# A change to a kernel

A Trainium2 kernel in raw Bass. Each change is traced through the code before it is run; then its result is given, and at the end why.

## The inputs

From the reference program:

~~~python
D_MODEL = 1024
BATCH = 1
SEQ = 256
DEPTH = 1
MIX_WIDTH = D_MODEL
N_MLSTM_HEADS = 4
MLSTM_HEAD_DIM = 128
MLSTM_WIDTH = N_MLSTM_HEADS * MLSTM_HEAD_DIM
N_SB_HEADS = 8
SB_HEAD_DIM = 64
SB_WIDTH = N_SB_HEADS * SB_HEAD_DIM
CONV_WIDTH = 4
MLSTM_CHUNK = 128
SB_BLOCK = 128
PROJ_WIDTH = 4 * MLSTM_WIDTH + 2 * N_MLSTM_HEADS + 3 * SB_WIDTH
PROJ_SPLITS = (2 * MLSTM_WIDTH, 3 * MLSTM_WIDTH, 4 * MLSTM_WIDTH,
               4 * MLSTM_WIDTH + N_MLSTM_HEADS, 4 * MLSTM_WIDTH + 2 * N_MLSTM_HEADS)
MEM_TOKENS = 256
N_XATTN_HEADS = 4
XATTN_HEAD_DIM = D_MODEL // N_XATTN_HEADS
PEER_HEADS = 8
PEER_N_KEYS = 128
PEER_N_EXPERTS = PEER_N_KEYS * PEER_N_KEYS
PEER_TOPK = 16
PEER_QUERY_DIM = 256
PEER_HALF = PEER_QUERY_DIM // 2
PEER_CHUNK = 128
EPS = 1e-6
DEPTH_2 = 2
N_META = 16
D_CONV = 512
CONV_A_WIDTH = 3
DN_HEADS = 4
DN_HEAD_DIM = 128
DN_DIM = DN_HEADS * DN_HEAD_DIM
DN_CONV_WIDTH = 4
DN_CHUNK = 64
D_MIX = D_CONV + DN_DIM
SWA_HEADS = 16
SWA_KV_HEADS = 4
def setup_inputs(seed=0):
    out = dict(first_inputs(seed))
    for name, value in second_inputs(seed + 1).items():
        if name != "x":
            out[name + "_2"] = value
    return out
def setup_inputs(seed=0):
    import zlib
    import numpy as np
    out = dict(_drawn_inputs(seed))
    spreads = {}
    factors = {'conv_b': 2.932,
     'igate_b': 64.0,
     'mlstm_norm_g': 3.519,
     'sb_norm_g': 3.438,
     'xattn_norm_g': 8.0,
     'mem_norm_g': 8.0,
     'ffn_norm_g': 7.608,
     'dn_norm_w_2': 3.315,
     'swa_q_norm_w_2': 8.0,
     'swa_k_norm_w_2': 8.0,
     'swa_sinks_2': 8.0}
    for name, (base, spread) in spreads.items():
        noise = np.random.default_rng([zlib.crc32(name.encode()), seed]).standard_normal(out[name].shape)
        drawn = base * np.exp(spread * noise) if base else spread * noise
        out[name] = __import__('jax').numpy.asarray(drawn.astype(out[name].dtype))
    for name, factor in factors.items():
        out[name] = (out[name] * factor).astype(out[name].dtype)
    return out
~~~

## The kernel

This version passes the check below. Parts that the changes do not touch are left out, as marked.

~~~python
from contextlib import ExitStack
import numpy as np
import concourse.bass as bass
from concourse import mybir
F32 = mybir.dt.float32
F32R = mybir.dt.float32r
U32 = mybir.dt.uint32
ALU = mybir.AluOpType
ACT = mybir.ActivationFunctionType
AX = mybir.AxisListType
P = 128
T1 = 256
T2 = 272
D = 1024
NC = 8
EPS = 1e-6
# ... lines 17 to 19 left out
SLOTW = 2048
# ... lines 21 to 23 left out
VEC = [("mix_g", 8), ("xat_g", 8), ("mem_g", 8), ("ffn_g", 8), ("fin_g", 8), ("conv_w", 32), ("conv_b", 8),
# ... lines 25 to 31 left out
    at, out = 0, {}
# ... lines 33 to 36 left out
VCOL, NVEC = columns(VEC)
# ... lines 38 to 46 left out
PLACE = {key: n for n, key in enumerate(ORDER)}
SHAPE = {name: (kc, f) for name, _, kc, f in STREAM}
N_PQ = PLACE[("pq", 0)]
N_L2 = PLACE[("w_in2", 0)]
N_ALL = len(ORDER)
STAGES = ["mix1", "xat", "peer", "fin", "mix2", "ffn0", "swa", "ffn1"]
# ... lines 53 to 60 left out
class Lane:
# ... lines 62 to 65 left out
    def stage(self, name):
        self.sem, self.name, self.n = self.sems[name], name, 0
    def up(self, *key):
        assert self.marks.get(key, (self.sem,))[0] is self.sem
        self.n += 1
        self.marks[key] = (self.sem, self.n)
        self.ends[self.name] = (self.sem, self.n)
        return self.sem, 1
    def at(self, *key):
        return self.marks[key] if self.final else self.marks.get(key, (self.sem, 0))
    def now(self):
        return self.sem, self.n
    def end(self, name):
        return self.ends.get(name, (self.sem, 0)) if self.final else (self.sem, 0)
    def wait_ge(self, sem, value):
        if value and self.passed.get(sem.name, 0) < value:
            self.passed[sem.name] = value
            self.e.wait_ge(sem, value)
def rounds(items, steps, depth, apart):
    live, todo, n, out = [], list(items), -1, []
# ... lines 86 to 91 left out
        out.append([(it, s) for it, s in live])
# ... lines 93 to 103 left out
def build(nc, d):
    top = ExitStack()
    with top:
        def sbuf(ctx, name, shape, dt=F32):
            return ctx.enter_context(nc.sbuf_tensor(name, shape, dt))
        def sem(name):
            return top.enter_context(nc.semaphore(name))
        T = Lane({s: sem(f"tensor_{s}") for s in STAGES})
        V = Lane({s: sem(f"vector_{s}") for s in STAGES})
        A = Lane({s: sem(f"scalar_{s}") for s in STAGES})
        G = Lane({s: sem(f"gpsimd_{s}") for s in STAGES})
        S = Lane({})
        con = sbuf(top, "con", [P, NCON])
        vec = sbuf(top, "vec", [P, NVEC])
        gates1 = sbuf(top, "gates1", [P, 8, 8])
        gates2 = sbuf(top, "gates2", [P, 8, 8])
        xT = sbuf(top, "xT", [P, NC, T2])
        XR = xT[:, :, 16:T2]
        sqT = sbuf(top, "sqT", [P, NC, T2])
        rsb = sbuf(top, "rsb", [P, T2])
# ... lines 124 to 131 stand in the diff
        mid = top.enter_context(ExitStack())
# ... lines 133 to 139 stand in the diff
            ks = sbuf(ph, "ks", [P, 4, T1])
            vs = sbuf(ph, "vs", [P, 2, 512])
            pre = sbuf(ph, "pre", [P, 2, 3 + T1])
            cacc = sbuf(ph, "cacc", [P, 2, T1])
# ... lines 144 to 151 stand in the diff
            oT = sbuf(ph, "oT", [P, 8, T1])
            eb = [sbuf(ph, f"eb{i}", [P, T1]) for i in range(8)]
            pT = [sbuf(ph, f"pT{i}", [P, 2, T1]) for i in range(4)]
            xst = sbuf(ph, "st", [P, 8, 4])
        mid.close()
# ... lines 157 to 162 stand in the diff
            htok = sbuf(ph, "htok", [P, 2, D])
            idx = sbuf(ph, "idx", [P, 2, P], U32)
# ... lines 165 to 177 stand in the diff
            best = sbuf(ph, "best", [P, 16])
            pos = sbuf(ph, "pos", [P, 16], U32)
            pij = sbuf(ph, "pij", [P, 2, 16], U32)
            pf = sbuf(ph, "pf", [P, 2, 16])
            eid = sbuf(ph, "eid", [P, 2, 16])
            sm = sbuf(ph, "sm", [P, 2])
# ... lines 184 to 190 stand in the diff
            qkv = sbuf(ph, "qkv", [P, 12, T2])
            pre2 = sbuf(ph, "pre2", [P, 2, 3 + T2])
# ... lines 193 to 232 left out
        s_meta, s_mem, s_sub, s_selb = sem("meta_loaded"), sem("mem_loaded"), sem("sub_loaded"), sem("selb_loaded")
# ... lines 234 to 236 left out
        s_w = [sem(f"v{i}_gathered") for i in range(NV_)]
        def C(name, lo=0, hi=None):
            at, n = CCOL[name]
            return con[:, at + lo:at + (n if hi is None else hi)]
        def vcol(name, i, np_=P):
            at, _ = VCOL[name]
            return vec[0:np_, at + i:at + i + 1]
        ident = C("ident")
        eps = C("eps")
# ... lines 246 to 249 left out
        def mm(out, pairs, start=True, stop=True):
            for k, pr in enumerate(pairs):
                ins = T.e.matmul(pr[2] if len(pr) > 2 else out, pr[0], pr[1], start=(start and k == 0),
                                 stop=(stop and k == len(pairs) - 1), skip_group_check=True)
            return ins
# ... lines 255 to 258 left out
        def act(out, in_, func, bias=0.0, scale=1.0, accum=None):
            if accum is None:
                return A.e.activation(out, in_, func, bias=bias, scale=scale)
            return A.e.activation(out, in_, func, bias=bias, scale=scale, accum_out=accum)
        def stt(out, a, s, b, op0, op1):
            return V.e.scalar_tensor_tensor(out=out, in0=a, scalar=s, in1=b, op0=op0, op1=op1)
        def ts(out, a, s1, op0, s2=None, op1=None):
            if op1 is None:
                return V.e.tensor_scalar(out, a, s1, None, op0)
            return V.e.tensor_scalar(out, a, s1, s2, op0, op1)
# ... lines 269 to 271 left out
        def loaded(n):
            return s_slab[n % NSLOT], 16 * (n // NSLOT + 1)
# ... lines 274 to 280 stand in the diff
            kc, f = SHAPE[name]
            return [wbuf(n)[:, q, 0:kc * f].rearrange("p (c f) -> p c f", c=kc) for q in range(2)]
        def split_scalar(n):
            w = slab(n)
            A.wait_ge(*loaded(n))
            if wuser(n) is not None:
                A.wait_ge(*T.at("slab", wuser(n)))
            copyA(wbuf(n)[:, 0, 0:w.shape[1]], w).then_inc(*A.up("whi", n))
        def split_vector(n):
            w, b = slab(n), wbuf(n)
            wd = w.shape[1]
            V.wait_ge(*A.at("whi", n))
            V.e.tensor_tensor(b[:, 1, 0:wd], w, b[:, 0, 0:wd].bitcast(F32), ALU.subtract).then_inc(*V.up("wlo", n))
        def split_tensor(n):
            T.wait_ge(*V.at("wlo", n))
        def ahead(n, split):
            if n < N_PQ:
                split(n + 1)
            elif n < N_L2:
                if n > N_PQ:
                    split(n)
            else:
                for m in ((n + 1, n + 2) if n == N_L2 else (n + 2,)):
                    if m < N_ALL:
                        split(m)
# ... lines 306 to 351 left out
        def gain_scalar(key, src, g, width, hi, c):
            act(hi[:, c, 0:width], src[:, c, 0:width], ACT.Copy, scale=vcol(g, c)).then_inc(*A.up(key, "hi", c))
        def square_scalar(key, src, width, c, sq=sqT):
            act(sq[:, c, 0:width], src[:, c, 0:width], ACT.Square).then_inc(*A.up(key, "sq", c))
        def root_scalar(key, width, bank, rs=rsb):
            A.wait_ge(*T.at(key, "sum"))
            act(rs[:, 0:width], bank[:, 0:width], ACT.Sqrt, bias=eps).then_inc(*A.up(key, "root"))
        def gain_vector(key, src, g, width, split, c):
            hi, lo = split
            V.wait_ge(*A.at(key, "hi", c))
            stt(lo[:, c, 0:width], src[:, c, 0:width], vcol(g, c), hi[:, c, 0:width].bitcast(F32),
                ALU.mult, ALU.subtract).then_inc(*V.up(key, "lo", c))
        def norm_of_vector(key, width, rs=rsb):
            V.wait_ge(*A.at(key, "root"))
            V.e.reciprocal(rs[:, 0:width], rs[:, 0:width]).then_inc(*V.up(key, "rs"))
            V.wait_ge(*V.now())
# ... lines 368 to 371 left out
        def squares_gpsimd(key, width, sq=sqT):
            G.wait_ge(*A.at(key, "sq", 0))
            for c in range(1, NC):
                G.wait_ge(*A.at(key, "sq", c))
                if c > 1:
                    G.wait_ge(*G.now())
                G.e.tensor_tensor(sq[:, 0, 0:width], sq[:, 0, 0:width], sq[:, c, 0:width], ALU.add).then_inc(*G.up(key, "acc"))
        def sum_tensor(key, width, bank, sq=sqT):
            T.wait_ge(*G.at(key, "acc"))
            mm(bank[:, 0:width], [(C("o1024"), sq[:, 0, 0:width])]).then_inc(*T.up(key, "sum"))
        def columns_tensor(key, blocks, bank, rs=rsb):
# ... lines 383 to 386 left out
        def scaled_vector(to, bank, key, width, rs=rsb, np_=P):
# ... lines 388 to 746 left out
        def mix1_scalar():
# ... lines 748 to 774 left out
            for i in (4, 5):
# ... lines 776 to 780 left out
                for j in range(2):
                    A.wait_ge(*T.at("pj", "w_in", i, j))
                    act(vtok[:, j, (i - 4) * 256:(i - 4) * 256 + 256], pbank("w_in", i, j)[:, 0:256], ACT.Copy,
                        scale=rcol[:, j:j + 1]).then_inc(*A.up("ev", "w_in", i, j))
# ... lines 785 to 792 left out
            for x in MIX:
# ... lines 794 to 799 left out
                if i > 11:
                    A.wait_ge(*T.at("pj", name, i, j))
                    act(vs[:, j, (i - 12) * 256:(i - 12) * 256 + 256], pbank(name, i, j)[:, 0:256], ACT.Copy,
                        scale=rcol[:, j:j + 1]).then_inc(*A.up("ev", name, i, j))
            A.wait_ge(*V.at("nm", "col"))
            for x in STK:
# ... lines 806 to 811 left out
                if i > 3:
                    A.wait_ge(*T.at("pj", name, i, j))
                    act(vtm[:, j, (i - 4) * 256:(i - 4) * 256 + 256], pbank(name, i, j)[:, 0:256], ACT.Copy,
                        scale=rcol[:, 2 + j:3 + j]).then_inc(*A.up("ev", name, i, j))
# ... lines 816 to 912 left out
        def stage_wait(q, name):
            for other in (T, V, A, G):
                q.wait_ge(*other.end(name))
# ... lines 916 to 941 left out
        def residual2_vector(c):
            gain_vector("np", XR, "ffn_g", T1, HP, c)
            ts(sqT[:, c, 0:T1], XR[:, c, :], vcol("ffn_g", c), ALU.mult).then_inc(*V.up("np", "xg"))
        def residual2_scalar(c):
            A.wait_ge(*V.at("ev", "wo", c // 2, c % 2))
            gain_scalar("np", XR, "ffn_g", T1, HP[0], c)
            square_scalar("np", XR, T1, c, HSQ)
        def xat_scalar():
            A.stage("xat")
# ... lines 951 to 957 stand in the diff
                    root_scalar("nx", T1, B[2])
# ... lines 959 to 964 left out
            for i in range(4):
                ahead(PLACE["wo", i], split_scalar)
# ... lines 967 to 971 left out
        def xat_gpsimd():
# ... lines 973 to 979 stand in the diff
            return [("choose", n, h, s) for s in range(19)]
        def peer_plan():
            out = scores_of(0) + [("tokens",)]
            out += [x for x in woven([[x] for x in choice_of(0, 0)], scores_of(1), 2)]
            todo = []
            for h in range(1, 7):
                todo += scores_of(h + 1) + choice_of(0, h)
            todo += choice_of(0, 7)
# ... lines 988 to 990 left out
            def pump(steps):
                for x in todo[:steps]:
                    out.append(x)
                    taken.add(x)
                del todo[:steps]
            for q in range(2 * P + LAG):
                if q < 2 * P:
                    n, e_ = divmod(q, P)
                    while ("choose", n, e_ // 16, 18) not in taken:
# ... lines 1000 to 1007 stand in the diff
        PEER = peer_plan()
        def cand_jobs(n, h):
            return [(sv_[:, q, :], si[:, q, :], sc[:, n, 2 * h + q, :], s2[:, q, 0:P]) for q in range(2)]
        def final_jobs():
            return [(best[:, :], pos[:, :], cand[:, :], s2[:, 0, :])]
        def before_choice(n, h):
            return (n, h - 1) if h else (n - 1, 7)
        def choose_vector(n, h, s):
            key = ("ch", n, h)
            pv, pi = pf[:, :, :], pij[:, :, :]
            if s in (0, 6):
                if s == 0:
                    V.wait_ge(*A.at("sc", n, h))
                else:
                    V.wait_ge(*V.at(*key, "cand"))
# ... lines 1023 to 1048 left out
                V.e.tensor_tensor(cand[:, :].rearrange("p (i j) -> p i j", i=16), a, b_, ALU.add).then_inc(*V.up(*key, "cand"))
# ... lines 1050 to 1055 left out
            elif s < 18:
                side, k = divmod(s - 12, 3)
                o3 = oneh[:, side, :].rearrange("p (k i) -> p k i", k=16)
                if k == 0:
                    V.wait_ge(*V.at(*key, "pf"))
                    V.e.tensor_tensor(o3, C("iota").unsqueeze(1).to_broadcast([P, 16, 16]),
                                      pf[:, side, :].unsqueeze(2).to_broadcast([P, 16, 16]), ALU.is_equal).then_inc(*V.up(*key, "hit", side))
                elif k == 1:
                    V.wait_ge(*V.at(*key, "hit", side))
                    V.e.tensor_tensor(o3, o3, sif[:, side, :].unsqueeze(1).to_broadcast([P, 16, 16]), ALU.mult).then_inc(*V.up(*key, "pick", side))
# ... lines 1066 to 1068 left out
            else:
                g = gat[:, n, h, :]
                V.wait_ge(*V.at(*key, "eid", 1))
                stt(eid[:, 0, :], eid[:, 0, :], 128.0, eid[:, 1, :], ALU.mult, ALU.add).then_inc(*V.up(*key, "expert"))
                V.wait_ge(*V.now())
                V.e.tensor_copy(idx[:, n, 16 * h:16 * h + 16], eid[:, 0, :]).then_inc(*V.up("idx", n, h))
                V.wait_ge(*A.at("gexp", n, h))
                V.e.reciprocal(sm[:, 1:2], sm[:, 0:1]).then_inc(*V.up(*key, "rsum"))
# ... lines 1077 to 1085 stand in the diff
                    if j == 0:
                        ahead(N_PQ + h, split_vector)
                    if j < 2:
                        V.wait_ge(*T.at("pj", "pq", h, j))
                        if h > 1:
                            V.wait_ge(*T.at("sc", h - 2))
                        scaled_vector(qpb[h % 2][:, j, :], pbank("pq", h, j)[:, 0:T1], "np", T1).then_inc(*V.up("ev", "pq", h, j))
# ... lines 1093 to 1096 left out
                elif x[0] == "u":
                    q = x[1]
                    n, e_ = divmod(q, P)
                    V.wait_ge(s_u[q % NU], 16 * (q // NU + 1))
# ... lines 1101 to 1127 stand in the diff
                if x[0] == "scores" and x[2] < 2:
                    if x[2] == 0:
                        ahead(N_PQ + x[1], split_scalar)
                elif x[0] == "scores":
                    h = x[1]
                    A.wait_ge(*T.at("sc", h))
                    for n in range(2):
                        copyA(sc[:, n, 2 * h:2 * h + 2, :].rearrange("p a b -> p (a b)"),
                              B[2 + h % 2][:, n * 256:n * 256 + 256]).then_inc(*A.up("sc", n, h))
                elif x[0] == "tokens":
                    A.wait_ge(*V.at("np", "col"))
                    for n in range(2):
                        for half in range(2):
                            A.wait_ge(*T.at("htok", n, half))
                            act(htok[:, n, half * 512:half * 512 + 512], B[4 + 2 * n + half][:, :], ACT.Copy,
                                scale=rcol[:, n:n + 1]).then_inc(*A.up("htok", n, half))
                elif x[0] == "choose" and x[3] == 10:
                    _, n, h, _ = x
                    g = gat[:, n, h, :]
                    A.wait_ge(*V.at("ch", n, h, "gap"))
# ... lines 1148 to 1162 stand in the diff
        def peer_gpsimd():
            stage_wait(G, "xat")
            G.stage("peer")
            for x in PEER:
                if x[0] in ("u", "v"):
                    q = x[1]
                    n, e_ = divmod(q, P)
# ... lines 1170 to 1176 stand in the diff
            T.stage("peer")
            def h_ready(c):
                T.wait_ge(*V.at("np", "lo", c))
            for x in PEER:
                if x[0] == "scores" and x[2] < 2:
                    proj("pq", x[1], x[2], HP, T1, h_ready)
                    if x[1:] == (0, 0):
                        stage_wait(T, "xat")
                        sum_tensor("np", T1, B[2], HSQ)
                elif x[0] == "scores":
                    h = x[1]
                    b = B[2 + h % 2]
                    T.wait_ge(s_sub, 16)
                    T.wait_ge(*V.at("ev", "pq", h, 1))
                    if h > 1:
                        T.wait_ge(*A.at("sc", 1, h - 2))
                        if h == 2:
                            T.wait_ge(*V.at("np", "col"))
                    elif h == 0:
                        T.wait_ge(*A.at("np", "root"))
                    for n in range(2):
# ... lines 1198 to 1203 stand in the diff
                    columns_tensor("np", TB, B[2])
                    for n in range(2):
                        for half in range(2):
                            for q in range(4):
                                ins = tr(B[4 + 2 * n + half][:, q * P:q * P + P], sqT[:, 4 * half + q, n * P:n * P + P], P)
                            ins.then_inc(*T.up("htok", n, half))
# ... lines 1210 to 1221 stand in the diff
                            if n:
                                T.wait_ge(*V.at("peer_x", 0, half))
                            else:
                                T.wait_ge(*V.at("ev", "pq", 7, half))
                            for r in range(4):
                                c = 4 * half + r
# ... lines 1228 to 1274 stand in the diff
            out = rounds([("unit", 0), ("unit", 1)], 9, 2, 1)
# ... lines 1276 to 1281 stand in the diff
                if todo:
                    live.append([todo.pop(0), 0])
                out.append([("chunk", ci, s) for ci, s in live])
# ... lines 1285 to 1287 left out
            out.append([("qe", 0, 0)])
# ... lines 1289 to 1296 left out
        LV = C("lvl").rearrange("p (l i) -> p l i", l=7)
# ... lines 1298 to 1300 left out
        def heads(bank, ln, n=None):
            n = n or ln
# ... lines 1303 to 1324 stand in the diff
            for x in MIX2:
                if x[0] == "pj":
                    proj(x[1], x[2], x[3], HH, T2, an_ready)
# ... lines 1328 to 1338 left out
        def delta_tensor(what, h, s):
            if what == "unit":
                q, sq = h, (bbt, kbe)[h]
# ... lines 1342 to 1404 left out
        def delta_scalar(what, h, s):
            if what == "unit":
                q, base, sq = h, (0, 4)[h], (bbt, kbe)[h]
# ... lines 1408 to 1431 left out
            def at(b, h):
                return b[0:ln, h * ln:h * ln + ln]
# ... lines 1434 to 1634 left out
        def side2_vector(i, j):
# ... lines 1636 to 1644 left out
            else:
# ... lines 1646 to 1652 left out
                elif part == 1:
# ... lines 1654 to 1656 left out
                    ts(cva[:, k, :], ain[:, k, 2:2 + T2], vcol("conv_a", 3 * c + 2), ALU.mult).then_inc(*V.up("ca0", c))
                    V.wait_ge(*V.now())
                    causal3_vector("ca", cva[:, k, :], ain[:, k, :], "conv_a", c)
                    V.e.tensor_tensor(cva[:, k, :], cva[:, k, :], rsb[:, :], ALU.mult).then_inc(*V.up("cas", c))
                else:
                    V.wait_ge(*V.at("cas", c))
                    V.wait_ge(*T.at("an0", "sum"))
                    V.e.tensor_tensor(sqT[:, c, :], b, cva[:, k, :], ALU.mult).then_inc(*V.up("ev", "w_in2", i, j))
                    V.marks["mix2", c] = V.now()
        def side2_scalar(i, j):
            if j == 0:
                ahead(N_L2 + i, split_scalar)
            if i < 6:
                z = sqT[:, 4 + 2 * (i - 4) + j, :]
                A.wait_ge(*V.at("ev", "w_in2", i, j))
                act(z, z, ACT.Silu).then_inc(*A.up("z", 2 * (i - 4) + j))
            elif i < 8:
                conv2_scalar(i, j)
# ... lines 1675 to 1682 stand in the diff
                V.e.memset(pre2[:, i, 0:3], 0.0).then_inc(*V.up("pad2", i))
            for j in range(2):
                conv2_vector(0, j)
            V.wait_ge(*T.at("gates2", 1))
            scaled_vector(be, B[6][0:4, 0:T2], "an0", T2, np_=4).then_inc(*V.up("be_raw"))
            scaled_vector(tmp2, B[7][0:4, 0:T2], "an0", T2, np_=4).then_inc(*V.up("dt_raw"))
            V.wait_ge(*V.now())
            ts(tmp2, tmp2, vcol("dtb", 0, 4), ALU.add).then_inc(*V.up("dtb"))
            V.wait_ge(*V.now())
            stt(gg, tmp2, -1.0, tmp2, ALU.mult, ALU.max).then_inc(*V.up("dabs"))
# ... lines 1693 to 1696 left out
            stt(sp_, tmp2, 0.0, gg, ALU.max, ALU.add).then_inc(*V.up("dsp"))
            V.wait_ge(*V.now())
            V.wait_ge(*A.at("alog"))
            ts(gg, sp_, ea4, ALU.mult, s2=-1.0, op1=ALU.mult).then_inc(*V.up("gg"))
            V.wait_ge(*V.now())
            for ci, (s, ln) in enumerate(CHUNKS):
                V.e.tensor_tensor_scan(bd[:, s:s + ln], C("one272")[0:4, 0:ln], gg[:, s:s + ln], 0.0, ALU.mult, ALU.add).then_inc(*V.up("decay", ci))
# ... lines 1704 to 1711 left out
            for x in MIX2:
                if x[0] == "pj":
                    side2_vector(x[2], x[3])
                elif x[0] == "chunk":
# ... lines 1716 to 1721 stand in the diff
                V.wait_ge(*A.at("m2hi", c))
                V.e.tensor_tensor(HH[1][:, c, :], sqT[:, c, :], HH[0][:, c, :].bitcast(F32), ALU.subtract).then_inc(*V.up("m2lo", c))
            for i in range(4):
                ahead(PLACE["w_out2", i], split_vector)
                for j in range(2):
                    add_x_vector("w_out2", i, j, T2)
                if i:
                    for c in (2 * i - 2, 2 * i - 1):
# ... lines 1730 to 1735 stand in the diff
        def mix2_scalar():
            A.stage("mix2")
# ... lines 1738 to 1742 left out
            act(gg, gg, ACT.Exp, scale=-1.0).then_inc(*A.up("dexp"))
            A.wait_ge(*A.now())
            act(gg, gg, ACT.Ln, bias=1.0).then_inc(*A.up("dln"))
            act(ea4, vcol("alog", 0, 4), ACT.Exp).then_inc(*A.up("alog"))
# ... lines 1747 to 2155 left out
        def swa_vector():
# ... lines 2157 to 2160 left out
            for x in SWA:
# ... lines 2162 to 2170 left out
                elif x[0] == "rcp":
                    rows_ = scaled_parts(x[1])[2]
# ... lines 2173 to 2198 left out
        def swa_scalar():
# ... lines 2200 to 2202 left out
            for x in SWA:
# ... lines 2204 to 2207 left out
                if x[0] == "pj" and x[1] == "sv":
# ... lines 2209 to 2212 left out
                    act(vt2[0:ln, n, i * 256:i * 256 + 256], pbank("sv", i, n)[0:ln, 0:256], ACT.Copy,
                        scale=rcol[0:ln, n:n + 1]).then_inc(*A.up("ev", "sv", i, n))
# ... lines 2215 to 2221 left out
                elif x[0] == "root":
                    _, bank, rows_, _, scale, _ = scaled_parts(x[1])
# ... lines 2224 to 2285 left out
        def gpsimd_program(e, final):
            G.begin(e, final)
# ... lines 2288 to 2294 stand in the diff
            G.stage("swa")
            squares_gpsimd("fn1", T2)
        for program in (tensor_program, vector_program, scalar_program, gpsimd_program):
            program(Dry(), False)
        block = top.enter_context(nc.Block())
# ... lines 2300 to 2314 left out
def constants():
    c = np.zeros((P, NCON), np.float32)
    def put(name, a):
        at, n = CCOL[name]
# ... lines 2319 to 2348 left out
    sq = np.zeros((P, 8, 16))
# ... lines 2350 to 2358 left out
def kernel(**inputs):
# ... lines 2360 to 2368 left out
    vec = np.zeros((P, NVEC), np.float32)
    def put(name, x):
        at, n = VCOL[name]
# ... lines 2372 to 2402 left out
        return np.repeat(x.reshape(D, 4, 1, 64), 2, axis=2).reshape(D, 512)
# ... lines 2404 to 2426 left out
~~~

## The check

Each version is built for the chip and then run in the instruction-level simulator with its race detector on. The run must end, and the outputs must be finite and agree with the reference within bounds. A version can fail by a data race, a semaphore race, a deadlock, NaN or inf, wrong values, a read of memory that it has not written, or a refusal by the build. The simulator fills memory that was never written with NaN and refuses most reads of bytes that still belong to an earlier tile.

## Change 1, to the kernel above

~~~diff
--- before.py
+++ after.py
@@ -124,8 +124,13 @@
         rcol = sbuf(top, "rcol", [P, 8])
         slabs = sbuf(top, "slabs", [P, NSLOT, SLOTW])
         B = [top.enter_context(nc.psum_tensor(f"bank{i}", [P, 512], F32)) for i in range(8)]
+        gfa = sbuf(top, "gfa", [P, 9])
+        WP = sbuf(top, "wp", [P, 2, SLOTW], F32R)
         zero = top.enter_context(ExitStack())
-        WP = sbuf(zero, "wp", [P, 2, SLOTW], F32R)
+        MM = [sbuf(zero, f"mm{q}", [P, NC, T1], F32R) for q in range(2)]
+        sc = sbuf(zero, "sc", [P, 2, 16, P])
+        memT, qk = (sc[:, i, :, :].rearrange("p (c x) b -> p c (x b)", x=2) for i in range(2))
+        HP = MM
         first = top.enter_context(ExitStack())
         WF = [WP, sbuf(first, "wf1", [P, 2, SLOTW], F32R)]
         H1 = [sbuf(first, f"h1{q}", [P, NC, T1], F32R) for q in range(2)]
@@ -133,7 +138,6 @@
         kTm = sbuf(mid, "kTm", [P, 8, T1])
         vtm = sbuf(mid, "vtm", [P, 2, D])
         with ExitStack() as ph:
-            qk = sbuf(ph, "qk", [P, 8, T1])
             vtok = sbuf(ph, "vtok", [P, 2, 512])
             og = sbuf(ph, "og", [P, 4, T1])
             qs = sbuf(ph, "qs", [P, 4, T1])
@@ -144,8 +148,6 @@
             rows = sbuf(ph, "rows", [4, 8, T1])
             ccol = sbuf(ph, "ccol", [P, 2, 4])
             t384 = [sbuf(ph, f"t384_{i}", [P, 384]) for i in range(8)]
-            memT = sbuf(ph, "memT", [P, 8, T1])
-            MM = [sbuf(ph, f"mm{q}", [P, NC, T1], F32R) for q in range(2)]
         mixed = qk
         with ExitStack() as ph:
             qT = sbuf(ph, "qT", [P, 8, T1])
@@ -157,6 +159,10 @@
         first.close()
         NU, NV_, GRP, LAG = 8, 6, 8, 12
         with ExitStack() as ph:
+            qpb = [sbuf(ph, f"qp{i}", [P, 2, T1]) for i in range(2)]
+            s2 = sbuf(ph, "s2", [P, 2, 256])
+            cand = sbuf(ph, "cand", [P, 256])
+            oneh = sbuf(ph, "oneh", [P, 2, 256])
             ur = [sbuf(ph, f"ur{i}", [P, D]) for i in range(NU)]
             vr = [sbuf(ph, f"vr{i}", [P, D]) for i in range(NV_)]
             dg = [sbuf(ph, f"dg{i}", [P, P]) for i in range(8)]
@@ -165,13 +171,7 @@
             gat = sbuf(ph, "gat", [P, 2, 8, 16])
             dots = sbuf(ph, "dots", [P, 2, P])
             acts = sbuf(ph, "acts", [P, 2, P])
-            qpb = [sbuf(ph, f"qp{i}", [P, 2, T1]) for i in range(2)]
-            s2 = sbuf(ph, "s2", [P, 2, 256])
-            cand = sbuf(ph, "cand", [P, 256])
-            oneh = sbuf(ph, "oneh", [P, 2, 256])
-            HP = [sbuf(ph, f"h1p{q}", [P, NC, T1], F32R) for q in range(2)]
             sub = sbuf(ph, "sub", [P, 16, P])
-            sc = sbuf(ph, "sc", [P, 2, 16, P])
             sv_ = sbuf(ph, "sv_", [P, 2, 16])
             si = sbuf(ph, "si", [P, 2, 16], U32)
             sif = sbuf(ph, "sif", [P, 2, 16])
@@ -184,7 +184,7 @@
         zero.close()
         ytok = sqT[:, :, :].rearrange("p c t -> p (c t)")
         HH = [sbuf(top, f"hh{q}", [P, NC, T2], F32R) for q in range(2)]
-        WHL = [sbuf(top, f"whl{i}", [P, 2, SLOTW], F32R) for i in range(3)]
+        WHL = [WP] + [sbuf(top, f"whl{i}", [P, 2, SLOTW], F32R) for i in (1, 2)]
         with ExitStack() as ph:
             ain = sbuf(ph, "ain", [P, 2, 2 + T2])
             cva = sbuf(ph, "cva", [P, 2, T2])
@@ -274,7 +274,7 @@
         def wbuf(n):
             return WF[n % 2] if n < N_PQ else WP if n < N_L2 else WHL[(n - N_L2) % 3]
         def wuser(n):
-            ring, lo = (2, 0) if n <= N_PQ else (1, N_PQ) if n < N_L2 else (3, N_L2)
+            ring, lo = (2, 0) if n <= N_PQ else (1, N_PQ) if n <= N_L2 else (3, N_L2)
             return n - ring if n - ring >= lo else None
         def weights(n):
             name = ORDER[n][0]
@@ -951,7 +951,6 @@
             residual_scalar(NC - 2)
             residual_scalar(NC - 1)
             stage_wait(A, "mix1")
-            A.e.dma_start(sub[:, :, :], d["subT"][:, :, :]).then_inc(s_sub, 16)
             for i in range(4):
                 ahead(PLACE["wq", i], split_scalar)
                 if i == 0:
@@ -973,7 +972,18 @@
             G.stage("xat")
             squares_gpsimd("nx", T1)
             squares_gpsimd("np", T1, HSQ)
-        HSQ = sc[:, 0, :, :].rearrange("p (c x) b -> p c (x b)", x=2)
+        HSQ = memT
+        EARLY = 2 * P - 40
+        BY_VECTOR = [2 * P - 1 - 2 * i for i in range(6)]
+        GROUPS = [[(a, a + GRP) for a in range(0, P, GRP)],
+                  [(a, a + GRP) for a in range(0, P - 16, GRP)] + [(112, 116), (116, 120)] + [(a, a + 2) for a in range(120, P, 2)]]
+        STARTS = {n * P + b - 1: n * P + a for n in range(2) for a, b in GROUPS[n]}
+        GROUP_OF = {n * P + q: n * P + b - 1 for n in range(2) for a, b in GROUPS[n] for q in range(a, b)}
+        vacc = htok[:, 0, :]
+        SQE = ytok[:, 0:8 * 144].rearrange("p (c t) -> p c t", c=NC)
+        SQL = ytok[:, 1088:1088 + D].rearrange("p (c t) -> p c t", c=NC)
+        def gf2(c):
+            return sub[:, c, :]
         def scores_of(h):
             return [("scores", h, s) for s in range(3)]
         def choice_of(n, h):
@@ -1000,8 +1010,11 @@
                         pump(1)
                     out.append(("u", q))
                     pump(2)
-                    if e_ % GRP == GRP - 1:
+                    if q in STARTS:
                         out.append(("act", q))
+                    if q == EARLY:
+                        assert not todo
+                        out.append(("early",))
                 if q >= LAG:
                     out.append(("v", q - LAG))
             return out
@@ -1077,9 +1090,13 @@
                 V.wait_ge(*V.now())
                 ts(g, g, sm[:, 1:2], ALU.mult).then_inc(*V.up("gat", n, h))
         def peer_vector():
+            V.stage("peer")
+            at, n = VCOL["an0"]
+            fg = VCOL["fin_g"][0]
+            V.e.tensor_tensor(gfa[:, 0:8], vec[:, at:at + n], vec[:, fg:fg + n], ALU.mult).then_inc(*V.up("gfa"))
+            ts(gfa[:, 8:9], eps, EPS, ALU.mult).then_inc(*V.up("eps2"))
+            norm_of_vector("np", T1)
             stage_wait(V, "xat")
-            V.stage("peer")
-            norm_of_vector("np", T1)
             for x in PEER:
                 if x[0] == "scores":
                     h, j = x[1], x[2]
@@ -1101,27 +1118,82 @@
                     V.wait_ge(*A.at("htok", n, 1))
                     u_ = ur[q % NU][:, :]
                     V.e.tensor_tensor_reduce(u_, u_, htok[:, n, :], 1.0, 0.0, ALU.mult, ALU.add, dots[:, n, e_:e_ + 1]).then_inc(*V.up("dot", q))
+                elif x[0] == "early":
+                    early_vector()
                 elif x[0] == "act":
                     n, e_ = divmod(x[1], P)
-                    gs = slice(e_ - GRP + 1, e_ + 1)
+                    gs = slice(STARTS[x[1]] % P, e_ + 1)
                     V.wait_ge(*A.at("gelu", x[1]))
                     V.wait_ge(*V.at("gat", n, e_ // 16))
                     V.e.tensor_tensor(acts[:, n, gs], acts[:, n, gs], gat[:, n, :, :].rearrange("p h k -> p (h k)")[:, gs],
                                       ALU.mult).then_inc(*V.up("act", x[1]))
-                elif x[0] == "v" and x[1] % P == P - 1:
-                    n = x[1] // P
-                    for half in range(2):
-                        V.wait_ge(*T.at("y", x[1], half))
-                        if n:
-                            V.wait_ge(*T.at("yT", 0, 1))
+                elif x[0] == "v":
+                    q = x[1]
+                    n, e_ = divmod(q, P)
+                    if q in BY_VECTOR:
+                        rows_, a_ = vr[q % NV_][:, :], acts[:, n, e_:e_ + 1]
+                        V.wait_ge(s_w[q % NV_], 16 * (q // NV_ + 1))
+                        V.wait_ge(*V.at("act", GROUP_OF[q]))
+                        if q == min(BY_VECTOR):
+                            ts(vacc, rows_, a_, ALU.mult).then_inc(*V.up("vacc", q))
                         else:
-                            V.wait_ge(*T.at("htok", 1, 1))
-                        V.e.tensor_copy(ytok[:, half * 512:half * 512 + 512], B[4 + 2 * n + half][:, :]).then_inc(*V.up("ytok", n, half))
-                        V.wait_ge(*T.at("yT", n, half))
-                        xs = XR[:, 4 * half:4 * half + 4, n * P:n * P + P]
-                        V.e.tensor_tensor(xs, B[half][:, :].rearrange("p (c t) -> p c t", c=4), xs, ALU.add).then_inc(*V.up("peer_x", n, half))
+                            V.wait_ge(*V.at("vacc", q - 2))
+                            stt(vacc, rows_, a_, vacc, ALU.mult, ALU.add).then_inc(*V.up("vacc", q))
+                    if e_ == P - 1:
+                        added_vector(n)
+        def added_vector(n):
+            for half in range(2):
+                hs = slice(half * 512, half * 512 + 512)
+                V.wait_ge(*T.at("y", last_of(n), half))
+                if n:
+                    V.wait_ge(*T.at("early"))
+                    V.wait_ge(*V.at("vacc", 2 * P - 1))
+                    V.e.tensor_tensor(ytok[:, hs], B[6 + half][:, :], vacc[:, hs], ALU.add).then_inc(*V.up("ytok", n, half))
+                else:
+                    V.wait_ge(*T.at("htok", 1, 1))
+                    V.e.tensor_copy(ytok[:, hs], B[4 + half][:, :]).then_inc(*V.up("ytok", n, half))
+            for half in range(2):
+                V.wait_ge(*T.at("yT", n, half))
+                xs = XR[:, 4 * half:4 * half + 4, n * P:n * P + P]
+                V.e.tensor_tensor(xs, B[half][:, :].rearrange("p (c t) -> p c t", c=4), xs, ALU.add).then_inc(*V.up("peer_x", n, half))
+        def last_of(n):
+            return max(q for q in range(n * P, n * P + P) if q not in BY_VECTOR)
+        def early_vector():
+            at = VCOL["an0"][0]
+            for c in range(NC):
+                ts(gf2(c), C("o1024"), vcol("fin_g", c), ALU.mult, s2=vcol("fin_g", c), op1=ALU.mult).then_inc(*V.up("gf2", 0, c))
+            for c in range(NC):
+                V.wait_ge(*V.at("gf2", 0, c))
+                stt(gf2(c), C("o1024"), EPS, gf2(c), ALU.mult, ALU.add).then_inc(*V.up("gf2", 1, c))
+            split_vector(N_L2)
+            for c in range(NC):
+                V.wait_ge(*A.at("early", "hi", c))
+                stt(HH[1][:, c, 16:144], XR[:, c, 0:P], gfa[:, c:c + 1], HH[0][:, c, 16:144].bitcast(F32),
+                    ALU.mult, ALU.subtract).then_inc(*V.up("early", "lo", c))
+                V.wait_ge(*A.at("early", "meta", c))
+                stt(HH[1][:, c, 0:16], xT[:, c, 0:16], vec[:, at + c:at + c + 1], HH[0][:, c, 0:16].bitcast(F32),
+                    ALU.mult, ALU.subtract).then_inc(*V.up("early", "metalo", c))
+            split_vector(N_L2 + 1)
+        def early_scalar():
+            split_scalar(N_L2)
+            A.wait_ge(*V.at("gfa"))
+            A.wait_ge(s_meta, 16)
+            A.wait_ge(*V.at("peer_x", 0, 1))
+            A.wait_ge(*V.at("ch", 1, 7, 3, 1))
+            for c in range(NC):
+                act(HH[0][:, c, 16:144], XR[:, c, 0:P], ACT.Copy, scale=gfa[:, c:c + 1]).then_inc(*A.up("early", "hi", c))
+                act(HH[0][:, c, 0:16], xT[:, c, 0:16], ACT.Copy, scale=vcol("an0", c)).then_inc(*A.up("early", "meta", c))
+            act(SQE, xT[:, :, 0:144], ACT.Square).then_inc(*A.up("early", "sq"))
+            split_scalar(N_L2 + 1)
+        def early_tensor():
+            T.wait_ge(*A.at("early", "sq"))
+            T.wait_ge(*V.at("gf2", 1, 7))
+            mm(B[2][:, 16:144], [(C("o1024"), SQE[:, c, 16:144]) for c in range(NC)])
+            mm(B[3][:, 16:144], [(gf2(c), SQE[:, c, 16:144]) for c in range(NC)])
+            mm(B[3][:, 0:16], [(C("o1024"), SQE[:, c, 0:16]) for c in range(NC)]).then_inc(*T.up("early"))
         def peer_scalar():
             stage_wait(A, "xat")
+            A.e.dma_start(sub[:, :, :], d["subT"][:, :, :]).then_inc(s_sub, 16)
             A.stage("peer")
             root_scalar("np", T1, B[2])
             for x in PEER:
@@ -1148,15 +1220,17 @@
                     if n + h:
                         A.wait_ge(*V.at("gat", *before_choice(n, h)))
                     act(g, g, ACT.Exp, accum=sm[:, 0:1]).then_inc(*A.up("gexp", n, h))
+                elif x[0] == "early":
+                    early_scalar()
                 elif x[0] == "act":
                     n, e_ = divmod(x[1], P)
-                    gs = slice(e_ - GRP + 1, e_ + 1)
+                    gs = slice(STARTS[x[1]] % P, e_ + 1)
                     A.wait_ge(*V.at("dot", x[1]))
                     act(acts[:, n, gs], dots[:, n, gs], ACT.Gelu).then_inc(*A.up("gelu", x[1]))
-                elif x[0] == "v":
+                elif x[0] == "v" and x[1] not in BY_VECTOR:
                     q = x[1]
                     n, e_ = divmod(q, P)
-                    A.wait_ge(*V.at("act", q - q % GRP + GRP - 1))
+                    A.wait_ge(*V.at("act", GROUP_OF[q]))
                     if q > 7:
                         A.wait_ge(*T.at("y", q - 8, 1))
                     act(dg[q % 8][:, :], ident, ACT.Copy, scale=acts[:, n, e_:e_ + 1]).then_inc(*A.up("diag", q))
@@ -1170,7 +1244,8 @@
                     buf, used, loads = (ur, NU, s_u) if x[0] == "u" else (vr, NV_, s_w)
                     G.wait_ge(*V.at("idx", n, e_ // 16))
                     if q >= used:
-                        G.wait_ge(*(V.at("dot", q - NU) if x[0] == "u" else T.at("y", q - NV_, 1)))
+                        G.wait_ge(*(V.at("dot", q - NU) if x[0] == "u" else
+                                    V.at("vacc", q - NV_) if q - NV_ in BY_VECTOR else T.at("y", q - NV_, 1)))
                     G.e.indirect_dma_start(buf[q % used][:, :], None, d[x[0]][:, :],
                                            bass.IndirectOffsetOnAxis(ap=idx[:, n, e_:e_ + 1], axis=0)).then_inc(loads[q % used], 16)
         def peer_tensor():
@@ -1198,6 +1273,8 @@
                         for j in range(2):
                             ins = mm(b[:, (2 * n + j) * P:(2 * n + j + 1) * P], [(qpb[h % 2][:, j, n * P:n * P + P], sub[:, 2 * h + j, :])])
                     ins.then_inc(*T.up("sc", h))
+                elif x[0] == "early":
+                    early_tensor()
                 elif x[0] == "tokens":
                     T.wait_ge(*V.at("np", "xg"))
                     T.wait_ge(*A.at("sc", 1, 0))
@@ -1210,12 +1287,13 @@
                 elif x[0] == "v":
                     q = x[1]
                     n, e_ = divmod(q, P)
-                    T.wait_ge(*A.at("diag", q))
-                    T.wait_ge(*A.at("htok", 1, 1))
-                    T.wait_ge(s_w[q % NV_], 16 * (q // NV_ + 1))
-                    for half in range(2):
-                        mm(B[4 + 2 * n + half][:, :], [(dg[q % 8][:, :], vr[q % NV_][:, half * 512:half * 512 + 512])],
-                           e_ == 0, e_ == P - 1).then_inc(*T.up("y", q, half))
+                    if q not in BY_VECTOR:
+                        T.wait_ge(*A.at("diag", q))
+                        T.wait_ge(*A.at("htok", 1, 1))
+                        T.wait_ge(s_w[q % NV_], 16 * (q // NV_ + 1))
+                        for half in range(2):
+                            mm(B[4 + 2 * n + half][:, :], [(dg[q % 8][:, :], vr[q % NV_][:, half * 512:half * 512 + 512])],
+                               e_ == 0, q == last_of(n)).then_inc(*T.up("y", q, half))
                     if e_ == P - 1:
                         for half in range(2):
                             T.wait_ge(*V.at("ytok", n, half))
@@ -1228,47 +1306,31 @@
                                 ins = tr(B[half][:, r * P:r * P + P], ytok[:, c * P:c * P + P], P)
                             ins.then_inc(*T.up("yT", n, half))
         def fin_vector():
+            V.stage("fin")
+            for c in range(NC):
+                V.wait_ge(*A.at("an0", "hi", c))
+                stt(HH[1][:, c, 144:T2], XR[:, c, P:T1], gfa[:, c:c + 1], HH[0][:, c, 144:T2].bitcast(F32),
+                    ALU.mult, ALU.subtract).then_inc(*V.up("an0", "lo", c))
             stage_wait(V, "peer")
-            V.stage("fin")
-            for c in range(1, NC, 2):
-                V.wait_ge(*V.at("peer_x", 1, c // 4))
-                V.e.tensor_tensor(sqT[:, c, 0:T1], XR[:, c, :], XR[:, c, :], ALU.mult).then_inc(*V.up("nf", "sq", c))
-            norm_of_vector("nf", T1)
-            V.wait_ge(*T.at("nf", "sum"))
-            for c in range(NC):
-                stt(XR[:, c, :], XR[:, c, :], vcol("fin_g", c), rsb[:, 0:T1], ALU.mult, ALU.mult).then_inc(*V.up("nf", "n", c))
-                if c > 1:
-                    gain_vector("an0", xT, "an0", T2, HH, c - 2)
-            for c in (NC - 2, NC - 1):
-                gain_vector("an0", xT, "an0", T2, HH, c)
-            split_vector(N_L2)
-            ahead(N_L2, split_vector)
+            split_vector(N_L2 + 2)
             norm_of_vector("an0", T2)
         def fin_scalar():
+            A.stage("fin")
+            for half in range(2):
+                A.wait_ge(*V.at("peer_x", 1, half))
+                for c in range(4 * half, 4 * half + 4):
+                    act(HH[0][:, c, 144:T2], XR[:, c, P:T1], ACT.Copy, scale=gfa[:, c:c + 1]).then_inc(*A.up("an0", "hi", c))
+                if half == 0:
+                    A.wait_ge(*T.at("yT", 1, 1))
+                act(SQL[:, 4 * half:4 * half + 4, :], XR[:, 4 * half:4 * half + 4, P:T1], ACT.Square).then_inc(*A.up("an0", "sq", half))
             stage_wait(A, "peer")
-            A.stage("fin")
-            for c in range(0, NC, 2):
-                A.wait_ge(*V.at("peer_x", 1, c // 4))
-                act(sqT[:, c, 0:T1], XR[:, c, :], ACT.Square).then_inc(*A.up("nf", "sq", c))
-            root_scalar("nf", T1, B[2])
-            split_scalar(N_L2)
-            A.wait_ge(s_meta, 16)
-            for c in range(NC):
-                A.wait_ge(*V.at("nf", "n", c))
-                gain_scalar("an0", xT, "an0", T2, HH[0], c)
-                square_scalar("an0", xT, T2, c)
-            ahead(N_L2, split_scalar)
-            root_scalar("an0", T2, B[2])
-        def fin_gpsimd():
-            G.stage("fin")
-            squares_gpsimd("an0", T2)
+            split_scalar(N_L2 + 2)
+            A.wait_ge(*T.at("an0", "sum"))
+            act(rsb[:, 16:T2], B[3][:, 16:T2], ACT.Sqrt, bias=gfa[:, 8:9]).then_inc(*A.up("an0", "root_x"))
+            act(rsb[:, 0:16], B[3][:, 0:16], ACT.Sqrt, bias=eps).then_inc(*A.up("an0", "root"))
+            act(rsf, B[2][:, 16:T2], ACT.Sqrt, bias=eps).then_inc(*A.up("nf", "root"))
         def fin_tensor():
-            stage_wait(T, "peer")
             T.stage("fin")
-            for c in range(NC):
-                T.wait_ge(*(V if c % 2 else A).at("nf", "sq", c))
-                ins = mm(B[2][:, 0:T1], [(C("o1024"), sqT[:, c, 0:T1])], c == 0, c == NC - 1)
-            ins.then_inc(*T.up("nf", "sum"))
         NL = [[i for i, q in enumerate(LEVELS) if q < ln] for _, ln in CHUNKS]
         CSTEPS = [9 + 4 * (len(x) - 1) for x in NL]
         def delta_rounds(idle):
@@ -1276,6 +1338,8 @@
             out = [[x + (s,) for x, s in r] for r in out]
             out += [[("bd", 0, 0)]] + [[("bd", h - 1, 1), ("bd", h, 0)] for h in range(1, 4)] + [[("bd", 3, 1)]]
             out += [[] for _ in range(max(0, idle - len(out)))]
+            for c in range(NC):
+                out[9 + c] = out[9 + c] + [("xs", c, 0)]
             out += [[("be", 0, 0)]] + [[("be", h - 1, 1), ("be", h, 0)] for h in range(1, 4)] + [[("be", 3, 1), ("kbe", 0, 0)]]
             live, todo = [], [1, 2, 0]
             while live or todo:
@@ -1303,22 +1367,29 @@
             return bank[0:ln, 0:4 * n].rearrange("p (h i) -> p h i", h=4)
         def wide(x):
             return x.unsqueeze(1).to_broadcast([x.shape[0], 4, x.shape[1]])
+        rsf = cva[:, 0, 0:T1]
+        gates2f = gates1
         def an_ready(c):
             T.wait_ge(*V.at("an0", "lo", c))
+        def an_sums_tensor():
+            T.wait_ge(*A.at("an0", "sq", 1))
+            mm(B[2][:, 144:T2], [(C("o1024"), SQL[:, c, :]) for c in range(NC)])
+            mm(B[3][:, 144:T2], [(gf2(c), SQL[:, c, :]) for c in range(NC)]).then_inc(*T.up("an0", "sum"))
         def mix2_tensor():
             T.stage("mix2")
             for i in range(4):
                 for j in range(2):
                     proj("w_in2", i, j, HH, T2, an_ready)
                     if (i, j) == (0, 0):
-                        T.wait_ge(*A.at("nf", "root"))
-                        sum_tensor("an0", T2, B[2])
+                        an_sums_tensor()
                     elif (i, j) == (0, 1):
-                        T.wait_ge(*V.at("gates2_g"))
+                        T.wait_ge(*V.at("gates2_f"))
                         for half in range(2):
-                            mm(B[6 + half][0:4, 0:T2], [(gates2[:, c, 4 * half:4 * half + 4], xT[:, c, :]) for c in range(NC)]).then_inc(*T.up("gates2", half))
+                            hs = slice(4 * half, 4 * half + 4)
+                            mm(B[6 + half][0:4, 16:T2], [(gates2f[:, c, hs], XR[:, c, :]) for c in range(NC)])
+                            mm(B[6 + half][0:4, 0:16], [(gates2[:, c, hs], xT[:, c, 0:16]) for c in range(NC)]).then_inc(*T.up("gates2", half))
             T.wait_ge(*V.at("decay", 2))
-            T.wait_ge(*A.at("an0", "root"))
+            T.wait_ge(*A.at("nf", "root"))
             for ci, (s, ln) in enumerate(CHUNKS):
                 ins = mm(B[3][0:ln, 4 * ci:4 * ci + 4], [(bd[:, s:s + ln], ident[0:4, 0:4])])
             ins.then_inc(*T.up("dcols"))
@@ -1675,8 +1746,10 @@
         def mix2_vector():
             V.stage("mix2")
             at, n = VCOL["an0"]
+            V.e.tensor_tensor(gates2f[:, :, :], gates2[:, :, :], gfa[:, 0:8].unsqueeze(2).to_broadcast([P, 8, 8]),
+                              ALU.mult).then_inc(*V.up("gates2_g"))
             V.e.tensor_tensor(gates2[:, :, :], gates2[:, :, :], vec[:, at:at + n].unsqueeze(2).to_broadcast([P, 8, 8]),
-                              ALU.mult).then_inc(*V.up("gates2_g"))
+                              ALU.mult).then_inc(*V.up("gates2_f"))
             for i in range(2):
                 V.e.memset(ain[:, i, 0:2], 0.0).then_inc(*V.up("za2", i))
             for i in range(2):
@@ -1716,6 +1789,8 @@
                     chunk_vector(x[1], x[2])
                 elif x[0] == "rec":
                     rec_vector(x[1], x[2])
+                elif x[0] == "xs":
+                    final_norm_vector(x[1])
                 else:
                     delta_vector(*x)
             for c in range(NC):
@@ -1730,6 +1805,14 @@
                         gain_vector("fn0", xT, "fn0", T2, FF[0][0], c)
             for c in (NC - 2, NC - 1):
                 gain_vector("fn0", xT, "fn0", T2, FF[0][0], c)
+        def final_norm_vector(c):
+            if c == 0:
+                V.wait_ge(*A.at("nf", "root"))
+                V.e.reciprocal(rsf, rsf).then_inc(*V.up("nf", "rs"))
+                V.wait_ge(*V.now())
+                V.wait_ge(*T.at("gates2", 1))
+            x = XR[:, c, :]
+            stt(x, x, vcol("fin_g", c), rsf, ALU.mult, ALU.mult).then_inc(*V.up("nf", "n", c))
         def mixed2_added(q, c):
             q.wait_ge(*V.at("ev", "w_out2", c // 2, c % 2))
             q.wait_ge(*V.at("m2lo", 7))
@@ -2288,7 +2371,6 @@
             mix1_gpsimd()
             xat_gpsimd()
             peer_gpsimd()
-            fin_gpsimd()
             mix2_gpsimd()
             G.stage("ffn0")
             squares_gpsimd("an1", T2)
~~~

### Trace

1. Hunks in order.
 - Allocation: `gfa` and `WP` go to `top`; `MM`, `sc` go to `zero`; `memT`, `qk` become halves of `sc`; `HP = MM`. `qpb`, `s2`, `cand`, `oneh` come first in the peer block; `WHL[0]` is `WP`.
 - `wuser`: ring 1 now includes N_L2.
 - The `sub` load moves from `xat_scalar` to `peer_scalar`.
 - `HSQ = memT`; new group tables, `vacc`, `SQE`, `SQL`, `gf2`.
 - `peer_plan`: uneven groups and an "early" item.
 - Vector peer: `gfa`, `vacc`, `added_vector`, `early_vector`. Scalar and Tensor get early parts, Tensor's using banks 2 and 3. GpSimd waits change for `vr`.
 - `fin_*`: the two norms are fused and `fin_gpsimd` goes. `mix2`: `an_sums_tensor`, `gates2f`, `rsf`, "xs" items.

2. Early writes over live peer tiles. After `zero.close()`, `HH` and `WHL[1:]` start where `MM` starts. `MM` takes 0..16384 bytes, `sc` 16384..32768, `qpb` ..36864, `s2` ..38912, `cand` ..39936, `oneh` ..41984, then `ur0`, `ur1` to 50176. `HH` takes 0..17408, `WHL[1]` ..33792, `WHL[2]` ..50176. Does early `HH` hit live data? It hits `MM` and the first 512 bytes of `sc`, within (n=0, h=0). All pq projections precede the last scores. Scalar waits `V.at("ch", 1, 7, 3, 1)`, which follows them through `sc`. `WHL[1]` touches the rest of `sc` and `qp0[:, 0]`, under the same wait. The line that ups that key is left out. `WHL[2]` reaches `ur1` but is split only after `stage_wait(A, "peer")`. These close on the printed waits, except the unseen key.

3. `WP` reuse. `wuser(N_L2)` gives N_L2-1, so `split_scalar(N_L2)` waits for the last pq slab's readers. For N_L2+1 and +2, n-3 < N_L2 gives None; N_L2+3 gives N_L2. Closed.

4. `sc` aliases. `mixed = qk` and `memT` belong to mix1. `HSQ` is written in xat and read by `sum_tensor("np", ...)`; Scalar writes `sc` only after `root_scalar("np")`, which waits for that sum. Scalar's `HP[0]` writes follow `stage_wait(A, "mix1")` and Vector's `HP[1]` writes follow Scalar's "hi". Closed.

5. Does `gf2` overwrite `sub` while scores read it? `assert not todo` means the choices are already emitted at q=216, and each waited on `A.at("sc", ...)`, itself after `T.at("sc", h)`. The moved load now follows `stage_wait(A, "xat")`, and Tensor still waits `s_sub`. Closed.

6. Groups. Page n=1 has eights to 112, then (112,116), (116,120) and pairs. For v(q) at loop step q+12, its group end is at most q+7, so the act item precedes it. Last trip: v(255) at step 267. Closed.

7. `vacc`. BY_VECTOR is 245..255 odd. First trip 245 writes; 247 waits `vacc` 245; 255 waits 253. `htok[:, 0]` was last read by dots of page 0. Diagonals: q=254 waits y 246 and q=243 waits y 235, both existing. GpSimd: v 251 waits `vacc` 245, v 250 waits y 244. `last_of(1)` is 254, which stops the bank 6/7 group; `ytok` waits both `T.at("y", 254, half)` and `vacc` 255. Closed.

8. `sqT` overlays. `SQE` is elements 0..1152, `SQL` 1088..2112, so they overlap by 64. `SQE` is written after `peer_x` 0 (page 0's transposes done), read by `early_tensor`, and `added_vector(1)` waits `T.at("early")` before rewriting `ytok`. `SQL` follows `peer_x` 1, hence that read. Closed.

9. PSUM. The early sums go in bank 2 columns 16:144 and bank 3 columns 16:144 then 0:16; the fin sums go in 144:272. Each `start=True` clears bits, not data, over the bank (the Trainium skill, "PSUM — Partial Sum Buffer"), and every earlier group has finished, so sums stay. The peer stage after early uses banks 0, 1, 6 and 7. Bank 3's next printed writer waits `A.at("nf", "root")`, which follows Scalar's last read of bank 3. In (0,0) bank 0 is free because `an0 lo` follows `peer_x` 1; (0,1) follows all `lo` waits. Closed for printed users.

10. Does removing `stage_wait(T, "peer")` let Tensor read `HH` early columns unordered? They count on the peer semaphore, while Tensor waits on fin. Vector itself waited for later peer counts (`V.at("vacc", 2 * P - 1)`) before its fin work, and each Vector `lo` waited for Scalar's `hi`. Closed.

11. Arithmetic. The fused scale is 1/sqrt(mean(f²x²) + eps(mean x² + eps)). `gf2` is f²/1024 + EPS/1024 and the bias `gfa[:, 8:9]` is eps·EPS, which matches; meta columns use the plain mean and `eps`. `gates2f` carries fin_g·an0; `gates2` carries an0 for meta. Reusing `gates1` follows the mix1 stage waits. Closed.

12. `gf2` read in mix2 while mix2 tiles overlay it? Vector enters mix2 after `norm_of_vector("an0", T2)`, hence after Tensor's sum; Scalar waits `T.at("an0", "sum")` too. GpSimd lost `fin_gpsimd` and its waits; the opening of `mix2_gpsimd` is left out, so whether it touches those bytes unordered is not shown.

13. Cycles. Scalar fin waits for the sum; Tensor's sum needs `an0 lo` and slab N_L2, both available earlier; Vector's `lo` precede its `stage_wait`. The early item needs only `peer_x` 0, choices and slab loads. No cycle in printed lines.

14. `gates2` in place: instruction one reads it, two overwrites it, on one in-order Vector queue, elementwise over the same order. This is write after read, and the second's output trails its own reads. The Trainium skill warns of read after write; it does not name this direction as unsafe.

15. `rsf` is `cva[:, 0]`, needed until xs 7 at round 16. The conv path writes `cva[:, k, :]` ("ca0"). The order of those pj items against rounds 9 to 16 is left out, as is the round count. If conv came first, values would be wrong; this is the open risk. Writing XR is safe: it waits `nf root` and `T.at("gates2", 1)`.

16. Weighing: every printed new access is ordered, except the `gates2` pair of step 14, which has no wait between. The riskiest is early `HH` over `MM`/`sc`, closed by `A.wait_ge(*V.at("ch", 1, 7, 3, 1))`. Residual risks are `rsf` lifetime (wrong values) and the unseen GpSimd start (a race). A pass is forecast.

Verdict before the run: it passes the check (chance of passing: 69 in 100).

### Result

The version passed the check.

## Why change 1 passed

A near version failed with a data race:

~~~text
RaceCondition: Single-core race (core 0)
READ(s2) without proper synchronization with prior op WRITE(whl2) which is Activation instruction #593, but this READ is only synchronized with Activation instructions through #592.
Prior Instruction I-5176 : ACT Activation wait:S[slab0_loaded]>=192 out=[dt.float32r@whl2_set:[[4096, 128], [1, 2048]]] in=[dt.float32@slabs_set:[[8192, 128], [1, 2048]], 0, 1, 0] func=ActivationFunctionType.Copy  update:S[scalar_fin]++1
[cut]
~~~

From that version to this one:

~~~diff
--- before.py
+++ after.py
@@ -981,9 +981,8 @@
         GROUP_OF = {n * P + q: n * P + b - 1 for n in range(2) for a, b in GROUPS[n] for q in range(a, b)}
         vacc = htok[:, 0, :]
-        SQE = sub[:, :, :].rearrange("p a b -> p (a b)")[:, 0:8 * 144].rearrange("p (c t) -> p c t", c=NC)
+        SQE = ytok[:, 0:8 * 144].rearrange("p (c t) -> p c t", c=NC)
         SQL = ytok[:, 1088:1088 + D].rearrange("p (c t) -> p c t", c=NC)
-        GF2 = [s2[:, :, :], oneh[:, :, :]]
         def gf2(c):
-            return GF2[c // 4].rearrange("p a b -> p (a b)")[:, c % 4 * P:c % 4 * P + P]
+            return sub[:, c, :]
         def scores_of(h):
             return [("scores", h, s) for s in range(3)]
@@ -1148,5 +1147,5 @@
                 V.wait_ge(*T.at("y", last_of(n), half))
                 if n:
-                    V.wait_ge(*T.at("yT", 0, 1))
+                    V.wait_ge(*T.at("early"))
                     V.wait_ge(*V.at("vacc", 2 * P - 1))
                     V.e.tensor_tensor(ytok[:, hs], B[6 + half][:, :], vacc[:, hs], ALU.add).then_inc(*V.up("ytok", n, half))
~~~

The fragile place is `gf2`. It is written in the peer stage and read again in `an_sums_tensor`, after the peer tiles have lost their addresses. `WHL[2]` spans bytes 33792 to 50176 from where `MM` starts. `s2` lies at 36864 to 38912 and `oneh` at 39936 to 41984, both inside it.

The near version kept `gf2` there through `GF2 = [s2[:, :, :], oneh[:, :, :]]`. `split_scalar(N_L2 + 2)` fills that `WHL[2]` in the fin stage, straight after the act that ups `("an0", "sq", 1)`. Tensor waits only `A.at("an0", "sq", 1)` before reading `gf2`. This fits the message: WRITE(whl2) is Activation #593 on `scalar_fin`, and the read is synchronized only through #592. The message does not print the reader; it is likely the bank 3 matmuls in `an_sums_tensor`.

Here `return sub[:, c, :]` puts `gf2` past byte 50176, behind the `ur`, `vr` and `dg` tiles, so no `WHL` split reaches it. Mix2 tiles may lie over `sub`, but Vector and Scalar enter mix2 only after waiting on the `T.at("an0", "sum")` chain. `SQE` then moved to `ytok`, where `V.wait_ge(*T.at("early"))` holds back the page 1 `ytok` writes. The deciding rule comes from the code and the message: a tile read in a later stage needs bytes that no unordered writer owns.

The trace in hindsight. The forecast was right. Steps 5, 8 and 12 decided it: `sub` is free when `gf2` is written, `ytok` waits for `T.at("early")`, and mix2 entry follows the `an0` sum. The list in step 13 leaves out the early item's waits on `V.at("gfa")` and `s_meta`, which the passing run shows close no cycle. Step 2 placed `WHL[2]` over bytes up to 50176, but no step compared that range with the late reads of `gf2`; step 16 named `HH` over `MM` and `sc` as riskiest instead. Steps 2, 9, 12 and 15 rest partly on left-out lines. In the simulator the result settles the open doubts over the `("ch", 1, 7, 3, 1)` key, the start of `mix2_gpsimd` and the life of `rsf`; the chip was not run.

To carry over. When a change makes one stage's tile live into a later stage whose buffers are allocated over it, compute the byte ranges and find the wait that orders the last read with every writer of the overlaying buffer.
